# A change to a kernel

A Trainium2 kernel in Tile. Each change is traced through the code before it is run; then its result is given, and at the end why.

## The inputs

From the reference program:

~~~python
D_MODEL = 1024
BATCH = 1
SEQ = 256
DEPTH = 2
CHUNK = 64
Q_BLOCK = 128
N_GROUPS = 4
GROUP_WIDTH = D_MODEL // N_GROUPS
D_MIX = N_GROUPS * GROUP_WIDTH
HEAD_DIM = 64
N_HEADS_G = GROUP_WIDTH // HEAD_DIM
DIFF_D = HEAD_DIM // 2
Q_LORA = 256
KV_LORA = 128
QK_NOPE = 64
QK_ROPE = 32
V_HEAD = HEAD_DIM
ROPE_THETA = 10000.0
IDX_HEADS = 8
IDX_DIM = 32
TOPK_MAX = 256
BAND_CHUNKS = 8
REL_CLIP = 128
D_FF = 2816
N_EXPERTS = 8
TOP_K = 2
D_FF_EXPERT = 3584
N_DENSE = (DEPTH + 1) // 2
N_MOE = DEPTH // 2
EPS = 1e-6
IN_LAYOUT = (
    ('a_q', N_HEADS_G * 2 * DIFF_D), ('a_k', N_HEADS_G * 2 * DIFF_D), ('a_v', N_HEADS_G * 2 * DIFF_D),
    ('b_qd', Q_LORA), ('b_kvd', KV_LORA), ('b_kr', QK_ROPE),
    ('c_q', GROUP_WIDTH), ('c_k', GROUP_WIDTH), ('c_v', GROUP_WIDTH),
    ('c_qi', IDX_HEADS * IDX_DIM), ('c_ki', IDX_DIM), ('c_wi', IDX_HEADS),
    ('d_q', GROUP_WIDTH), ('d_k', GROUP_WIDTH), ('d_v', GROUP_WIDTH),
)
DEPTH_2 = 1
GRID_W = 64
CTX_LEN = 256
def setup_inputs(seed=0):
    out = dict(first_inputs(seed))
    for name, value in second_inputs(seed + 1).items():
        if name != "x":
            out[name + "_2"] = value
    return out
def setup_inputs(seed=0):
    import zlib
    import numpy as np
    out = dict(_drawn_inputs(seed))
    spreads = {}
    factors = {'diff_lambda': 3.683,
     'mla_q_norm_g': 8.0,
     'mla_kv_norm_g': 3.783,
     'band_rel_bias': 3.748,
     'norm_mix_2': 8.0,
     'norm_ffn_2': 8.0,
     'qk_conv_b_2': 200.0,
     'mlstm_norm_2': 30.576,
     'attn_sink_2': 8.0,
     'ffn_conv_b_2': 23.379}
    for name, (base, spread) in spreads.items():
        noise = np.random.default_rng([zlib.crc32(name.encode()), seed]).standard_normal(out[name].shape)
        drawn = base * np.exp(spread * noise) if base else spread * noise
        out[name] = jnp.asarray(drawn.astype(out[name].dtype))
    for name, factor in factors.items():
        out[name] = (out[name] * factor).astype(out[name].dtype)
    return out
~~~

## The kernel

This version passes the check below. Parts that the changes do not touch are left out, as marked.

~~~python
import math
from contextlib import ExitStack
import numpy as np
import concourse.bass as bass
import concourse.tile as tile
from concourse import mybir
F32 = mybir.dt.float32
F32R = mybir.dt.float32r
I32 = mybir.dt.int32
U32 = mybir.dt.uint32
BF16 = mybir.dt.bfloat16
AF = mybir.ActivationFunctionType
OP = mybir.AluOpType
AX = mybir.AxisListType
PSUM = bass.MemoryType.PSUM
P = 128
D = 1024
S = 256
KD = D // P
EPS = 1e-6
NEG = -1e30
HD = 64
D_FF = 2816
N_E = 8
F_E = 3584
CUT_PRIO = 500
# ... lines 27 to 32 stand in the diff
COLS = {}
_n = 0
for _name, _w in (("c", 8), ("c_2", 8), ("c_ctx", 8),
                  ("mixg0", 8), ("mixg1", 8), ("ffng0", 8), ("ffng1", 8), ("mixg2", 8), ("ffng2", 8),
                  ("adab0", 48), ("adab1", 48), ("adab2", 48), ("fng1", 8), ("fng2", 8),
                  ("mlag0", 3), ("mlag1", 3),
# ... lines 39 to 44 left out
for _name, _w in (("ident", 128), ("dist", 256), ("ropeb", 256), ("tri", 128), ("iota", 128)):
# ... lines 46 to 48 left out
class Kern:
    def __init__(self, ctx, tc, a, dbg=None):
        self.fillers, self.hold = [], []
        self.ctx, self.tc, self.nc, self.a, self.dbg = ctx, tc, tc.nc, a, dbg or {}
        pool = lambda name, bufs, **k: ctx.enter_context(tc.tile_pool(name=name, bufs=bufs, **k))
        self.cp = pool("consts", 1)
        self.raws = pool("raws", RAWS)
        self.sp = pool("split", 4)
        self.wk = pool("work", 2)
        self.sm = pool("small", 4)
        self.ps = pool("ps", 2, space=PSUM)
        self.b1c = ExitStack()
        self.b1 = self.b1c.enter_context(tc.tile_pool(name="b1", bufs=1))
# ... lines 62 to 65 left out
    def mm(self):
        return self.ps.tile([P, 512], F32, name="mm")
    def big(self):
        return self.ps.tile([P, 1024], F32, name="big")
    def sml(self):
        return self.ps.tile([P, 512], F32, name="sml")
    def raw(self, a, b):
        t = self.raws.tile([P, 2048], F32, name="raw")
        return t[:, :a * b].rearrange("p (a b) -> p a b", a=a)
    def load_cols(self, w, c0, c1):
        v = self.raw(8, c1 - c0)
        self.nc.sync.dma_start(v, w[:, c0:c1].rearrange("(k p) c -> p k c", p=P))
        return v
    def load_rows(self, w, r0, nk, c0=0, c1=D):
        v = self.raw(nk, c1 - c0)
        self.nc.sync.dma_start(v, w[r0:r0 + nk * P, c0:c1].rearrange("(k p) c -> p k c", p=P))
        return v
# ... lines 83 to 94 stand in the diff
        if axis == "c":
            n = min(1024 // a, b)
            for c0 in range(0, b, n):
                u = self.hilo(a, n)
                self.cut(*u, src[:, :, c0:c0 + n])
                units.append(u)
            def get(k, c0, c1):
                u = units[c0 // n]
                c = c0 // n * n
                return [t[:, k, c0 - c:c1 - c] for t in u]
        else:
            n = max(1, 1024 // b)
            for k0 in range(0, a, n):
                u = self.hilo(min(n, a - k0), b)
                self.cut(*u, src[:, k0:k0 + n, :])
                units.append(u)
            def get(k, c0, c1):
                return [t[:, k % n, c0:c1] for t in units[k // n]]
        return get
# ... lines 114 to 116 left out
    def mm3_T(self, out, w, X, c0, c1, k0=0, nk=KD, start=True, stop=True):
        xh, xl = X
        mm = self.nc.tensor.matmul
        for k in range(nk):
            wh, wl = w(k, c0, c1)
            mm(out, wh, xh[:, k0 + k, :], start=start and k == 0, stop=False)
            mm(out, wh, xl[:, k0 + k, :], start=False, stop=False)
            mm(out, wl, xh[:, k0 + k, :], start=False, stop=stop and k == nk - 1)
    def mm3_N(self, out, w, X, t0, c0, c1, k0=0, nk=KD, start=True, stop=True):
        xh, xl = X
        mm = self.nc.tensor.matmul
        for k in range(nk):
            wh, wl = w(k, c0, c1)
            mm(out, xh[:, k0 + k, t0:t0 + P], wh, start=start and k == 0, stop=False)
            mm(out, xh[:, k0 + k, t0:t0 + P], wl, start=False, stop=False)
            mm(out, xl[:, k0 + k, t0:t0 + P], wh, start=False, stop=stop and k == nk - 1)
    def rsqrt(self, m, scale):
        nc = self.nc
        n = m.shape[1]
        x = self.tiny(16)[:, :n]
        ti = self.tiny(16, I32)[:, :n]
        y = self.tiny(16)[:, :n]
        t = self.tiny(16)[:, :n]
        nc.vector.tensor_scalar(x, m, scale, EPS, op0=OP.mult, op1=OP.add)
        nc.vector.tensor_scalar(ti, x.bitcast(I32), 1, None, op0=OP.logical_shift_right)
        nc.vector.tensor_scalar(y.bitcast(I32), ti, -1.0, float(0x5F3759DF), op0=OP.mult, op1=OP.add)
        for _ in range(3):
            nc.vector.tensor_mul(t, y, y)
            nc.vector.scalar_tensor_tensor(t, t, -0.5, x, op0=OP.mult, op1=OP.mult)
            nc.vector.scalar_tensor_tensor(y, t, 1.5, y, op0=OP.add, op1=OP.mult)
        return y
    def rsqrt2(self, x):
        nc = self.nc
        ti, y, h, u = self.tiny(2, I32), self.tiny(2), self.tiny(2), self.tiny(2)
        nc.vector.tensor_scalar(ti, x.bitcast(I32), 1, None, op0=OP.logical_shift_right)
        nc.vector.tensor_scalar(y.bitcast(I32), ti, -1.0, float(0x5F3759DF), op0=OP.mult, op1=OP.add)
        nc.vector.tensor_scalar(h, x, -0.5, None, op0=OP.mult)
        for _ in range(3):
            for b in range(2):
                yb, ub = y[:, b:b + 1], u[:, b:b + 1]
                nc.vector.tensor_scalar(ub, h[:, b:b + 1], yb, yb, op0=OP.mult, op1=OP.mult)
            for b in range(2):
                yb, ub = y[:, b:b + 1], u[:, b:b + 1]
                self.rs_end = nc.vector.tensor_scalar(yb, ub, 1.5, yb, op0=OP.add, op1=OP.mult)
        return y
# ... lines 162 to 164 left out
    def prologue(self):
        nc, a, cp = self.nc, self.a, self.cp
        self.cols = cp.tile([P, N_COLS], F32, name="cols")
# ... lines 168 to 172 left out
        self.ident = self.const[:, CONST["ident"][0]:CONST["ident"][1]]
        self.tri = self.const[:, CONST["tri"][0]:CONST["tri"][1]]
        self.iota = self.const[:, CONST["iota"][0]:CONST["iota"][1]]
        self.ones = cp.tile([P, P], F32, name="ones")
        nc.vector.memset(self.ones, 1.0)
        self.zeros = cp.tile([P, P], BF16, name="zeros")
        nc.vector.memset(self.zeros, 0.0)
        self.eb = cp.tile([P, 2, 2], F32, name="eb")
        nc.vector.memset(self.eb, 0.0)
        for b in range(2):
            nc.vector.memset(self.eb[:, b, b:b + 1], 1.0)
        sc = cp.tile([P, 24], F32, name="silu_c")
        nc.scalar.activation(sc, self.cols[:, 0:24], AF.Silu)
        self.cstat = []
        for l in range(2):
            t = cp.tile([P, 8, 32], F32, name=f"cstat{l}")
# ... lines 189 to 200 left out
        self.mod = [cp.tile([P, 6, 8], F32, name=f"mod{l}") for l in range(3)]
        self.modc = cp.tile([P, 2, 8], F32, name="modc")
        self.xT = cp.tile([P, KD, S], F32, name="xT")
        self.flip(x, self.xT)
    def flip(self, x, out):
        nc = self.nc
        for q in range(2):
            pt = self.big().rearrange("p (k t) -> p k t", k=4)
            for k in range(4):
                for b in range(2):
                    d0 = (4 * q + k) * P
                    nc.tensor.transpose(pt[:, k, b * P:(b + 1) * P], x[:, b, d0:d0 + P], self.ident)
            nc.scalar.activation(out[:, 4 * q:4 * q + 4, :], pt, AF.Copy)
    def ada_row(self, l, j):
        nc, a = self.nc, self.a
        w = a["ada_w"][l] if l < 2 else a["w_ada_2"][0]
        st = self.cstat[0 if l < 2 else 1]
        ps = self.sml()
        for kk in range(2):
            v = self.load_rows(w, kk * 512, 4, j * 512, (j + 1) * 512)
            for g in range(4):
                nc.tensor.matmul(ps[32 * g:32 * g + 32, :], st[:, 4 * kk + g, :], v[:, g, :],
                                 start=kk == 0, stop=kk == 1)
        row = self.wk.tile([P, 512], F32, name="arow")
        nc.scalar.activation(row, ps, AF.Copy)
        return row
    def fill(self, n=1):
        for _ in range(n):
            if self.fillers:
                self.fillers.pop(0)()
    def fill_all(self):
        self.fill(len(self.fillers))
    def plan(self, l, parts):
        for p in parts:
            for hf in range(2):
                self.fillers.append(lambda l=l, p=p, hf=hf: self.ada_cols(l, p, hf))
    def ada_cols(self, l, part, hf):
        nc = self.nc
        n = 2 if l == 2 and part < 2 else 1
        row = self.ada_row(l, 2 * part + hf)
        pt = self.sml()
        for b in range(4):
            nc.tensor.transpose(pt[:, b * P:(b + 1) * P], row[:, b * P:(b + 1) * P], self.ident)
        pt = pt.rearrange("p (b g r) -> p b g r", b=4, g=4)
        cs = slice(hf * 4, hf * 4 + 4)
        bias = self.col(f"adab{l}", part * 8 + hf * 4, 4)
        for t in range(n):
            m = (self.mod[l], self.modc)[t][:, part, cs]
            nc.vector.tensor_reduce(m, pt[:, :, :, t], axis=AX.X, op=OP.add)
            nc.vector.tensor_add(m, m, bias)
# ... lines 251 to 284 stand in the diff
        hi, lo = self.b8(), self.b8()
        for k in range(KD):
            t = self.tk()
            nc.vector.scalar_tensor_tensor(t, x[:, k, :], sc[:, k:k + 1], RS, op0=OP.mult, op1=OP.mult)
            nc.scalar.activation(hi[:, k, :], t, AF.Identity, bias=sh[:, k:k + 1])
            nc.vector.scalar_tensor_tensor(lo[:, k, :], t, sh[:, k:k + 1], hi[:, k, :], op0=OP.add, op1=OP.subtract)
        return hi, lo
    def next_norm(self, sc, sh):
        X = []
        return X, lambda st: X.extend(self.norm_out(self.xT, self.stat_rs(st), sc, sh))
    def b8(self):
        return self.wk.tile([P, KD, S], F32R, name="b8", bufs=4)
    def tiny(self, n, dt=F32):
        return self.sm.tile([P, 16], dt, name="tiny", bufs=32)[:, :n]
    def t4(self, pool, shape):
        return pool.tile(shape, F32, name="t4", bufs=self.nb[0])
    def t2(self, pool, shape):
        return pool.tile(shape, F32, name="t2", bufs=self.nb[1])
    def t1(self, pool, shape):
        return pool.tile(shape, F32, name="t1", bufs=self.nb[2])
    def projT(self, src, X, n=256, ps=None, wide=False):
        w = self.split(src, "c")
        if wide:
            ps = self.big()
        ps = (self.mm() if ps is None else ps).rearrange("p (a t) -> p a t", a=2)[:, :, :S]
# ... lines 310 to 312 left out
    def projN(self, src, X):
        w = self.split(src, "k")
        ps = self.mm().rearrange("p (a t) -> p a t", a=2)
        for b in range(2):
            self.mm3_N(ps[:, b, :src.shape[2]], w, X, b * P, 0, src.shape[2])
        return ps
    def evac(self, pool, ps, name, scale=None, eng="act", bufs=None):
        t = self.t2(pool, [P, 2, S])
        if eng == "act":
            self.nc.scalar.activation(t, ps, AF.Copy, scale=1.0 if scale is None else scale)
        elif scale is None:
            self.nc.vector.tensor_copy(t, ps)
        else:
            self.nc.vector.tensor_scalar(t, ps, scale, None, op0=OP.mult)
        return t
    def soft_pv(self, at, src, L, nm, v, kt, b, order=(0, 2, 1, 3), scale=None):
        nc = self.nc
        nb = L // P
        s = self.tiny(4)
        e = self.t4(at, [P, 4, S])[:, :, :L]
        for j in range(4):
            nc.scalar.activation(e[:, j, :], src[:, j, :], AF.Exp, bias=nm[:, j:j + 1],
                                 scale=1.0 if scale is None else scale, accum_out=s[:, j:j + 1])
        r = self.tiny(4)
# ... lines 337 to 340 left out
        for c in range(nb):
            pt = self.sml().rearrange("p (h q) -> p h q", h=4)
            for h in range(4):
                nc.tensor.transpose(pt[:, h, :], e[:, order.index(h), c * P:(c + 1) * P], self.ident)
            nc.scalar.activation(PT[:, c], pt, AF.Copy)
        po = self.sml()[:, :S].rearrange("p (a q) -> p a q", a=2)
# ... lines 347 to 351 left out
    def qk4(self, q, k, b, L):
        pl = self.big().rearrange("p (r a s) -> p r a s", r=2, a=2)[:, :, :, :L]
        for a in range(2):
            for r in range(2):
                rows = slice(64 * r, 64 * r + 64)
# ... lines 357 to 368 left out
    def proj_c(self, at, l, X, ld):
# ... lines 370 to 373 left out
        src = kw_w[:, :, None, 0:32].to_broadcast([P, 8, 4, 32])
# ... lines 375 to 440 left out
        self.nc.vector.tensor_reduce(nm, lg, axis=AX.X, op=OP.max, negate=True)
        self.soft_pv(at, lg, L, nm, v, kt, b)
    def attn_d(self, at, l, p):
# ... lines 444 to 447 left out
        src = bass.AP(tensor=rb.tensor, offset=rb.offset + l * 4 * w, ap=[[1, P], [w, 4], [1, S]])
# ... lines 449 to 459 left out
    def attn_a(self, at, l, p):
# ... lines 461 to 464 left out
        lv = sv[:, 64:192].rearrange("p (a b c) -> p a b c", a=2, b=2)
# ... lines 466 to 468 left out
        nc.vector.tensor_reduce(d2, pr, axis=AX.X, op=OP.add)
# ... lines 470 to 476 left out
        for b in (1, 0):
# ... lines 478 to 512 left out
            sq = self.t1(at, [P, 4, 64])
# ... lines 514 to 517 left out
            rs = self.rsqrt(ms, 1.0 / 64)
# ... lines 519 to 524 left out
    def proj_b(self, at, l, X, ld):
# ... lines 526 to 536 left out
        sq = [self.t1(at, [P, S]) for _ in range(3)]
# ... lines 538 to 563 left out
    def up_b(self, at, p):
        nc = self.nc
        sq, qn, kvd, kB, uq, ukv, gq, tab = p
# ... lines 567 to 574 left out
        rs = self.rsqrt(ms, 1.0 / 128)
        sq2 = self.tiny(2)
        nc.vector.tensor_scalar(sq2, rs[:, 0:2], 96 ** -0.5, None, op0=OP.mult)
        nsq = self.tiny(2)
        nc.vector.tensor_scalar(nsq, sq2, -1.0, None, op0=OP.mult)
        pb = self.sml()
        for b in range(2):
            dg = self.t1(at, [P, P])
            nc.vector.tensor_scalar(dg, self.ident, rs[:, 2 + b:3 + b], None, op0=OP.mult)
            nc.tensor.matmul(pb[:, b * P:(b + 1) * P], self.ones, dg, start=True, stop=True)
# ... lines 585 to 587 left out
        pu = self.big().rearrange("p (h t) -> p h t", h=4)
# ... lines 589 to 591 left out
        nc.scalar.activation(qB[0:64], pu[0:64], AF.Copy)
        rt = self.t4(at, [96, 4, S])
        nc.vector.tensor_mul(qB[64:96], pu[64:96], tab[64:96, None, :].to_broadcast([32, 4, S]))
        nc.vector.tensor_mul(rt[64:96], pu[96:128], tab[96:128, None, :].to_broadcast([32, 4, S]))
        nc.vector.tensor_add(qB[64:96], qB[64:96], rt[64:96])
        pu = self.big().rearrange("p (h t) -> p h t", h=4)
        for h in range(4):
            nc.tensor.matmul(pu[0:64, h, :], ukv[:, h, 0:64], kvn, start=True, stop=True)
        nc.scalar.activation(kB[0:64], pu[0:64], AF.Copy)
        v = self.t2(at, [P, 2, S])
        pv = self.mm().rearrange("p (a t) -> p a t", a=2)
        for b in range(2):
            nc.tensor.matmul(pv[:, b, :], kvn[:, b * P:(b + 1) * P], ukv[:, :, 64:128], start=True, stop=True)
        nc.scalar.activation(v, pv, AF.Copy)
        return qB, kB, v, sq2, nsq
    def attn_b(self, at, p):
        nc = self.nc
        qB, kB, v, sq2, nsq = p
        for b in (1, 0):
            L = (b + 1) * P
            pl = self.big().rearrange("p (h s) -> p h s", h=4)[:, :, :L]
# ... lines 613 to 615 left out
            nm = self.tiny(4)
            nc.vector.tensor_reduce(nm, pl, axis=AX.X, op=OP.max)
            nc.vector.tensor_scalar(nm, nm, nsq[:, b:b + 1], None, op0=OP.mult)
            self.soft_pv(at, pl, L, nm, v, 2, b, order=(0, 1, 2, 3), scale=sq2[:, b:b + 1])
    def out_proj(self, w, X, nk, gate, then, pair=False):
        nc = self.nc
        def group(k0):
            if pair and k0 >= 4:
                v = self.raw(2, D)
# ... lines 625 to 627 left out
                return k0, self.split(v, "k"), X
            return k0, self.split(self.load_rows(w, k0 * P, 2), "k"), X
        ys = self.open_rows()
        for k0 in range(0, nk - 4, 2):
            self.rows_mm(ys, [group(k0)], False)
        self.last_rows(ys, [group(k0) for k0 in range(nk - 4, nk, 2)], gate, then)
    def open_rows(self):
        bs = [self.big() for _ in range(2)]
        ys = [t[:, i * 512:(i + 1) * 512].rearrange("p (i t) -> p i t", i=2) for t in bs for i in range(2)]
        for y in ys:
            self.nc.tensor.matmul(y, self.zeros, self.zeros[:, 0:1, None].to_broadcast([P, 2, S]),
                                  start=True, stop=False)
        return ys
    def rows_mm(self, ys, groups, stop, us=range(4)):
        for u in us:
            for i in range(2):
                c0 = (2 * u + i) * P
                for n, (k0, sp, X) in enumerate(groups):
                    self.mm3_T(ys[u][:, i, :], sp, X, c0, c0 + P, k0=k0, nk=2, start=False,
                               stop=stop and i == 1 and n == len(groups) - 1)
    def last_rows(self, ys, groups, gate, then):
        st = []
# ... lines 650 to 665 stand in the diff
        self.oT = (self.b8(), self.b8())
        self.nb = (6, 8, 8)
        with self.tc.tile_pool(name=f"at{l}", bufs=2) as at:
            def ld(c0, n=256):
                v = self.load_cols(w, c0, c0 + n)
                self.fill()
                return v
            T = lambda c, sc=None: self.evac(at, self.projT(ld(c), X), "t", scale=sc)
# ... lines 674 to 693 left out
    def ffn0(self, X, then):
        nc, a = self.nc, self.a
        w1, w3, w2 = a["ffn_w1"][0], a["ffn_w3"][0], a["ffn_w2"][0]
        def up(fp, f):
            v1 = self.load_cols(w1, f * 256, (f + 1) * 256)
            v3 = self.load_cols(w3, f * 256, (f + 1) * 256)
            v2 = self.load_rows(w2, f * 256, 2)
            self.fill()
            pa = self.projT(v1, X, wide=f == 0)
            pb = self.projT(v3, X, ps=self.sml())
            return self.act_mul(fp, pa, pb, AF.Silu), v2
        self.ffn(up, self.mod[0][:, 5, :], then)
    def ffn(self, up, gate, then):
        nf = D_FF // 256
        with self.tc.tile_pool(name="ff", bufs=2) as fp:
            prev = []
            for f in range(nf):
                prev.append(up(fp, f))
                if f == 0:
                    ys = self.open_rows()
                if len(prev) == 2 and f < nf - 1:
                    h, v = prev.pop(0)
                    self.rows_mm(ys, [(0, self.split(v, "k"), h)], False)
            self.last_rows(ys, [(0, self.split(v, "k"), h) for h, v in prev], gate, then)
    def moe_route(self, mp):
        nc, a = self.nc, self.a
        mod = self.mod[1]
        tok = lambda t: t.rearrange("p k t -> p (k t)").rearrange("p (b d) -> p b d", b=2)
        rw = mp.tile([P, KD, N_E], F32, name="router", bufs=1)
        nc.gpsimd.dma_start(rw, a["moe_router"][0].rearrange("(k p) e -> p k e", p=P))
        mx = mp.tile([P, 2, 8], F32, name="mx", bufs=1)
        ix = mp.tile([P, 2, 8], U32, name="ix", bufs=1)
        ixf = mp.tile([P, 2, 2], F32, name="ixf", bufs=1)
        oh = mp.tile([P, 2, 2, N_E], F32, name="oh", bufs=1)
# ... lines 728 to 733 stand in the diff
            sc, sh = mod[:, 4, :], mod[:, 3, :]
# ... lines 735 to 754 stand in the diff
            for b in range(2):
# ... lines 756 to 761 stand in the diff
            nc.vector.reciprocal(g[:, 2, :], g[:, 2, :])
            nc.vector.tensor_mul(g[:, 3, :], g[:, 1, :], g[:, 2, :])
            for b in range(2):
                nc.vector.tensor_scalar(comb[:, b, :], oh[:, b, 0, :], g[:, 2, b:b + 1], None, op0=OP.mult)
# ... lines 766 to 797 stand in the diff
        for b in range(2):
            for i in range(2):
                nc.vector.tensor_scalar(Sm[:, b, i, :], self.iota, pos[:, b, 2 * pair + i:2 * pair + i + 1], None,
                                        op0=OP.is_equal)
        Sf = Sm.bitcast(F32)
        n = 4 if first else 2
        XT = [[mp.tile([P, KD, P], F32R, name=n, bufs=3) for n in ("XTh", "XTl")] for _ in range(2)]
        for j, X in enumerate((Xh, Xl)):
            for k2 in range(KD // n):
                pg = (self.big() if first else self.mm()).rearrange("p (k s) -> p k s", k=n)
# ... lines 808 to 811 left out
                for i in range(2):
                    out, src = XT[i][j][:, n * k2:n * k2 + n, :], pg[:, :, i * P:(i + 1) * P]
                    if first and i == 1:
                        nc.vector.tensor_copy(out, src)
                    else:
                        nc.scalar.activation(out, src, AF.Copy)
        ST, gs = [], []
        for i in range(2):
            pt = self.sml()
            for b in range(2):
                nc.tensor.transpose(pt[:, b * P:(b + 1) * P], Sf[:, b, i, :], self.ident)
            for b in range(2):
                nc.tensor.matmul(pt[:, S:S + 1], Sf[:, b, i, :], self.comb[:, b, 2 * pair + i:2 * pair + i + 1],
                                 start=b == 0, stop=b == 1)
            st = mp.tile([P, S], F32R, name="ST", bufs=3)
            nc.vector.tensor_copy(st, pt[:, :S])
            gg = mp.tile([P, 1], F32, name="gs", bufs=4)
            nc.vector.tensor_copy(gg, pt[:, S:S + 1])
# ... lines 830 to 845 stand in the diff
                    self.exp_down(ys, nch, *prev)
                    if prev[1] == nch - 1:
# ... lines 848 to 870 stand in the diff
        nc.scalar.activation(h, ps[0], AF.Silu)
        nc.vector.tensor_mul(h, h, ps[1])
        pt = self.big()[:, :512].rearrange("p (k s) -> p k s", k=4)
        for k in range(4):
            nc.tensor.transpose(pt[:, k, :], h[:, k * P:(k + 1) * P], self.ident)
        hh = mp.tile([P, 4, P], F32R, name="hTh")
        hl = mp.tile([P, 4, P], F32R, name="hTl")
        nc.scalar.activation(hh, pt, AF.Copy)
        nc.vector.tensor_sub(hl, pt, hh)
        return hh, hl
    def exp_down(self, ys, nch, e, c, h):
        if c == 0:
            ys[e] = self.big()
        y = ys[e]
        for k in range(0, 4, 2):
            sp = self.split(self.load_rows(self.a["moe_w2"][0, e], c * 512 + k * P, 2), "k")
            for hf in range(2):
                self.mm3_N(y[:, hf * 512:(hf + 1) * 512], sp, h, 0, hf * 512, (hf + 1) * 512, k0=k, nk=2,
                           start=c == 0 and k == 0, stop=c == nch - 1 and k == 2)
    def exp_out(self, mp, y, gs):
        nc = self.nc
        yh = mp.tile([P, D], F32R, name="yh", bufs=1)
        yl = mp.tile([P, D], F32R, name="yl", bufs=1)
        for i in range(2):
            cs = slice(i * 512, (i + 1) * 512)
            nc.scalar.activation(yh[:, cs], y[:, cs], AF.Copy, scale=gs)
            nc.vector.scalar_tensor_tensor(yl[:, cs], y[:, cs], gs, yh[:, cs], op0=OP.mult, op1=OP.subtract)
        return yh, yl
    def exp_scatter(self, ST, ev, st=None):
        nc = self.nc
        for u in range(4):
            p = self.mm().rearrange("p (i t) -> p i t", i=2)
            with self.tc.manual_schedule(engines={nc.tensor.engine}):
                for i in range(2):
# ... lines 905 to 913 stand in the diff
        nc.scalar.activation(g, pa, func)
        nc.vector.tensor_mul(g, g, pb)
        hh = fp.tile([P, 2, S], F32R, name="ffh")
        hl = fp.tile([P, 2, S], F32R, name="ffl")
# ... lines 918 to 927 stand in the diff
        w = a["w_in_2"][0]
        def ld(c0, n=256):
            v = self.load_cols(w, c0, c0 + n)
            self.fill()
            return v
        mod = self.mod[2]
        C = self.C
        with self.tc.high_priority(offset=NORM_PRIO):
            RS = self.stat_rs(st)
# ... lines 937 to 944 stand in the diff
            self.nb = (0, 2, 0)
            c2 = bp.tile([P, 3 * P + 2 * S + 2], F32, name="const2")
            nc.gpsimd.dma_start(c2, a["const2"])
            self.maskU, self.maskL, self.perm = c2[:, 0:P], c2[:, P:2 * P], c2[:, 2 * P:3 * P]
            self.cos2, self.sin2 = c2[:, 3 * P:3 * P + S], c2[:, 3 * P + S:3 * P + 2 * S]
            gbc = c2[:, 3 * P + 2 * S:3 * P + 2 * S + 1]
            sink = bp.tile([P, 8], F32, name="sink")
            nc.gpsimd.dma_start(sink, a["attn_sink_2"].to_broadcast([P, 8]))
            mg = bp.tile([P, 512], F32, name="mg")
            nc.gpsimd.dma_start(mg, a["mlstm_norm_2"].to_broadcast([P, 512]))
            gates = self.mlstm_gates(ld(2048, 16), C, X, gbc)
            h = bp.tile([P, 2, 4, P], F32, name="h")
            for i in range(2):
# ... lines 958 to 961 left out
                wv = self.split(ld(1024 + 256 * i), "k")
                for j, Y in enumerate((C, X)):
                    ps = self.mm().rearrange("p (b h d) -> p b h d", b=2, h=2)
                    for b in range(2):
                        self.mm3_N(ps[:, b], wv, Y, b * P, 0, 256)
                    for b in range(2):
                        nc.scalar.activation(v[:, 2 * j + b, :, 0:P], ps[:, b], AF.Copy)
# ... lines 969 to 972 left out
                nc.vector.tensor_mul(og, og, mg[:, None, i * 256:(i + 1) * 256].to_broadcast([P, 2, 256]))
# ... lines 974 to 976 left out
            for i in range(2):
                wq = self.raw(8, 256)
# ... lines 979 to 983 left out
            for b in range(2):
                pt = self.sml().rearrange("p (k q) -> p k q", k=4)
                for hd in range(4):
                    nc.tensor.transpose(pt[:, hd, :], h[:, b, hd, :], self.ident)
# ... lines 988 to 992 left out
    def mlstm_gates(self, wg, C, X, gbc):
# ... lines 994 to 997 left out
        for j, r in enumerate((0, 64, 32, 96)):
            self.cut(vh[:, :, r:r + 4], vl[:, :, r:r + 4], wg[:, :, 4 * j:4 * j + 4])
        ps = self.mm()
        for j, Y in enumerate((C, X)):
            self.mm3_T(ps[:, j * S:(j + 1) * S], self.pair(vh, vl), Y, 0, P)
        r0, r1 = [bp.tile([P, 4, S], F32, name="E", bufs=4).rearrange("p (a b) t -> p a (b t)", a=2)[0:64] for _ in range(2)]
        li, fr, lf, z = r0[:, 0, :], r0[:, 1, :], r1[:, 0, :], r1[:, 1, :]
        nc.vector.tensor_scalar(li, ps[0:64], gbc[0:64], None, op0=OP.add)
        gb2 = bp.tile([64, 1], F32, name="gb2")
        nc.vector.tensor_copy(gb2, gbc[64:128])
        nc.vector.tensor_scalar(fr, ps[64:128], gb2, None, op0=OP.add)
        nc.scalar.activation(lf, fr, AF.Abs)
        nc.scalar.activation(lf, lf, AF.Exp, scale=-1.0)
# ... lines 1011 to 1068 left out
    def mlstm_head(self, hd, q, k, v, gates, h):
        nc, bp = self.nc, self.bp
        cols, nM = gates
        st = self.big().rearrange("p (s t) -> p s t", s=4)
# ... lines 1073 to 1110 left out
    def mlstm_merge(self, h, og, i):
# ... lines 1112 to 1117 left out
        rs = self.rsqrt(ss, 1.0 / P)
        for n, (tb, t) in enumerate(hs):
            hv = h[:, tb, 2 * i + t, :]
# ... lines 1121 to 1135 left out
    def attn_kv(self, src, C, X):
# ... lines 1137 to 1146 left out
        for j, Y in enumerate((C, X)):
            for b in range(2):
                self.mm3_N(pv[:, 2 * j + b, :], w, Y, b * P, P, 2 * P)
        nc.scalar.activation(va, pv, AF.Copy)
        return K, va
    def attn_q(self, src, X, t0, qa):
        nc = self.nc
        ps = self.mm().rearrange("p (a t) -> p a t", a=2)
        sv = src.rearrange("p k (g i d) -> p k i g d", g=2, i=2)
        for i in range(2):
# ... lines 1157 to 1160 left out
            nc.scalar.activation(u, ps[:, i, :], AF.Copy, scale=64 ** -0.5)
            self.rope2(qa[:, t0 + i, :], u)
    def win_attn(self, b, qa, K, va, sink):
        nc, bp = self.nc, self.bp
        po = self.mm().rearrange("p (i q) -> p i q", i=4)
        sk = sink.rearrange("p (g i) -> p i g", g=2)
        for i in range(4):
            pl = self.big().rearrange("p (g s) -> p g s", g=2)
            for g in range(2):
                rows = slice(64 * g, 64 * g + 64)
# ... lines 1171 to 1173 left out
            nc.vector.tensor_add(pl[:, :, off:off + P], pl[:, :, off:off + P], mask[:, None, :].to_broadcast([P, 2, P]))
            mx = self.tiny(2)
            nc.vector.tensor_reduce(mx, pl, axis=AX.X, op=OP.max)
            nc.vector.tensor_max(mx, mx, sk[:, i, :])
            nm = self.tiny(2)
            nc.vector.tensor_scalar(nm, mx, -1.0, None, op0=OP.mult)
            es = self.tiny(2)
            nc.vector.tensor_add(es, nm, sk[:, i, :])
            nc.scalar.activation(es, es, AF.Exp)
            s = self.tiny(2)
            e = bp.tile([P, 2, 512], F32, name="E", bufs=4)
# ... lines 1185 to 1190 left out
            PT = bp.tile([P, 2, 4, P], F32, name="E", bufs=4)
            for g in range(2):
                pt = self.sml().rearrange("p (c q) -> p c q", c=4)
                for c in range(4):
                    nc.tensor.transpose(pt[:, c, :], e[:, g, c * P:(c + 1) * P], self.ident)
                nc.scalar.activation(PT[:, g], pt, AF.Copy)
# ... lines 1197 to 1201 left out
    def ffn2(self, X, then):
        nc, a = self.nc, self.a
        wu, wd = a["w_up_2"][0], a["w_down_2"][0]
        def up(fp, f):
            va = self.load_cols(wu, f * 256, (f + 1) * 256)
            vv = self.load_cols(wu, D_FF + f * 256, D_FF + (f + 1) * 256)
            v2 = self.load_rows(wd, f * 256, 2)
            pa = self.projT(va, X, wide=f == 0)
            pb = self.projT(vv, X, ps=self.sml())
# ... lines 1211 to 1214 left out
                self.conv3(u[:, i:i + 1, :], pa[:, i:i + 1, :], None, taps, self.col("fcb", t, 1))
            return self.act_mul(fp, u, pb, AF.Gelu_apprx_tanh), v2
        self.ffn(up, self.mod[2][:, 5, :], then)
    def finish(self):
        nc = self.nc
        out = self.a["out"].rearrange("o (b p) d -> b p (o d)", p=P)
        g = self.col("fng2")
        def then(st):
            m = self.tiny(2)
            nc.vector.tensor_scalar(m, st[0][:, 0:2], 1.0 / D, EPS, op0=OP.mult, op1=OP.add)
            rs = self.rsqrt2(m)
            xg = self.raw(8, S)
            for k in range(KD):
                nc.scalar.activation(xg[:, k, :], self.xT[:, k, :], AF.Copy, scale=g[:, k:k + 1])
            for b in range(2):
                pt = self.big()
                o = self.raw(2, 512)
                for i in range(2):
                    for k in range(4 * i, 4 * i + 4):
                        nc.tensor.transpose(pt[:, k * P:(k + 1) * P], xg[:, k, b * P:(b + 1) * P], self.ident)
                    src = pt[:, i * 512:(i + 1) * 512]
                    if i:
                        nc.scalar.activation(o[:, i, :], src, AF.Copy, scale=rs[:, b:b + 1])
                    else:
                        nc.vector.tensor_scalar(o[:, i, :], src, rs[:, b:b + 1], None, op0=OP.mult)
                nc.sync.dma_start(out[b], o.rearrange("p i d -> p (i d)"))
        return then
def body(tc, a, dbg=None, stop=None):
    with ExitStack() as ctx:
        k = Kern(ctx, tc, a, dbg)
        k.prologue()
        mod = lambda l, i: k.mod[l][:, i, :]
# ... lines 1247 to 1249 left out
        X = k.norm_out(k.xT, k.stats(k.xT), mod(0, 1), mod(0, 0))
        k.mix(0, X)
        X, then = k.next_norm(mod(0, 4), mod(0, 3))
        k.out_proj(a["w_out"][0], k.oT, KD, mod(0, 2), then)
        k.tap("xm0", k.xT)
        k.plan(1, (0, 1, 3, 4, 2))
        X2, then = k.next_norm(mod(1, 1), mod(1, 0))
        k.ffn0(X, then)
        k.fill_all()
        k.tap("x0", k.xT)
        k.plan(1, (5,))
        k.plan(2, (0, 1, 3, 4))
        k.mix(1, X2)
# ... lines 1263 to 1269 stand in the diff
        k.mix2(st)
        X, then = k.next_norm(mod(2, 4), mod(2, 3))
        k.out_proj(a["w_out_2"][0], k.oT, KD, mod(2, 2), then, pair=True)
        k.ffn2(X, k.finish())
def pack(inp):
    f = lambda n: np.asarray(inp[n])
    colv = lambda v: np.ascontiguousarray(np.asarray(v).reshape(-1, P).T)
    parts = {"c": colv(f("c")[0]), "c_2": colv(f("c_2")[0]), "c_ctx": colv(f("c_ctx_2"))}
    for l in range(2):
# ... lines 1279 to 1282 left out
    for l in range(3):
        b = f("ada_b")[l] if l < 2 else f("b_ada_2")[0]
        parts[f"adab{l}"] = np.concatenate([colv(b[j * D:(j + 1) * D]) for j in range(6)], 1)
# ... lines 1286 to 1292 left out
    put = lambda n, v: cst.__setitem__((slice(None), slice(*CONST[n])), v)
    put("ident", np.eye(P, dtype=np.float32))
# ... lines 1295 to 1302 left out
    put("tri", (t < np.arange(P)[None, :]).astype(np.float32))
# ... lines 1304 to 1310 left out
    pos = np.arange(S)
    d = np.arange(P) % 64
    coord = np.where((d < 32)[:, None], (pos // 64)[None, :], (pos % 64)[None, :]).astype(np.float32)
# ... lines 1314 to 1316 left out
    for j, r in enumerate((0, 64, 32, 96)):
# ... lines 1318 to 1323 left out
    for n in ("x", "ada_w", "ada_b", "w_ada_2", "b_ada_2", "w_in", "w_out", "mla_w_uq", "mla_w_ukv",
              "ffn_w1", "ffn_w3", "ffn_w2",
              "moe_router", "moe_w1", "moe_w3", "moe_w2", "ctx_2", "w_in_2",
# ... lines 1327 to 1329 left out
def kernel(**inputs):
# ... lines 1331 to 1337 left out
    aps["out"] = nc.dram_tensor("out_0_dram", (1, S, D), F32, kind="ExternalOutput").ap()
# ... lines 1339 to 1342 left out
~~~

## The check

Each version is built for the chip and then run in the instruction-level simulator with its race detector on. The run must end, and the outputs must be finite and agree with the reference within bounds. A version can fail by a data race, a semaphore race, a deadlock, NaN or inf, wrong values, a read of memory that it has not written, or a refusal by the build. The simulator fills memory that was never written with NaN and refuses most reads of bytes that still belong to an earlier tile. Tile gives a tile its slot at its first write; tiles of one tag take their slots in the order in which the code first writes them, while other ready work may be reordered; a deadlock over slots is found when the kernel is built.

## Change 1, to the kernel above

~~~diff
--- before.py
+++ after.py
@@ -27,6 +27,8 @@
 HOLD = 4
 NORM_PRIO = 2000
 RAWS = 8
+AHEAD = 6
+TK = 3
 A_Q, A_K, A_V, B_QD, B_KVD, B_KR = 0, 256, 512, 768, 1024, 1152
 C_Q, C_K, C_V, C_QI, C_KI, C_WI = 1184, 1440, 1696, 1952, 2208, 2240
 D_Q, D_K, D_V = 2248, 2504, 2760
@@ -83,12 +85,16 @@
     def hilo(self, a, b):
         return tuple(self.sp.tile([P, 1024], F32R, name=n)[:, :a * b].rearrange("p (a b) -> p a b", a=a) for n in ("hi", "lo"))
     def cut(self, hv, lv, src):
+        hold = self.hold.pop() if self.hold else ()
         with self.tc.high_priority(offset=CUT_PRIO):
-            self.nc.scalar.activation(hv, src, AF.Copy)
-            with ExitStack() as st:
-                if self.hold:
-                    st.enter_context(self.tc.issue_after(self.hold.pop().ins))
-                self.nc.vector.tensor_sub(lv, src, hv)
+            for i, out in enumerate((hv, lv)):
+                with ExitStack() as st:
+                    if hold:
+                        st.enter_context(self.tc.issue_after(hold[i].ins))
+                    if i == 0:
+                        self.nc.scalar.activation(hv, src, AF.Copy)
+                    else:
+                        self.nc.vector.tensor_sub(lv, src, hv)
     def split(self, src, axis):
         a, b = src.shape[1], src.shape[2]
         units = []
@@ -251,34 +257,30 @@
             if part in (1, 4):
                 g = self.col(("mixg" if part == 1 else "ffng") + str(l), hf * 4, 4)
                 nc.vector.scalar_tensor_tensor(m, m, 1.0, g, op0=OP.add, op1=OP.mult)
-    def stat_add(self, st, u, x):
-        nc = self.nc
-        if u == 0:
+    def stat_add(self, st, k, x):
+        nc = self.nc
+        if k == 0:
             st.append(self.sml())
-        sq = self.wk.tile([P, 2, S], F32, name="arow")
-        nc.scalar.activation(sq, x, AF.Square)
-        for i in range(2):
-            for b in range(2):
-                nc.tensor.matmul(st[0][:, 0:2], sq[:, i, b * P:(b + 1) * P], self.eb[:, b, :],
-                                 start=u == 0 and i == 0 and b == 0, stop=u == 3 and i == 1 and b == 1)
+        sq = self.tk()
+        self.sq_end = nc.scalar.activation(sq, x, AF.Square)
+        for b in range(2):
+            nc.tensor.matmul(st[0][:, 0:2], sq[:, b * P:(b + 1) * P], self.eb[:, b, :],
+                             start=k == 0 and b == 0, stop=k == KD - 1 and b == 1)
     def stat_rs(self, st):
         nc = self.nc
         m = self.tiny(2)
         nc.vector.tensor_scalar(m, st[0][:, 0:2], 1.0 / D, EPS, op0=OP.mult, op1=OP.add)
         rs = self.rsqrt2(m)
-        dg = self.tk().rearrange("p (b t) -> p b t", b=2)
-        nc.vector.tensor_scalar(dg[:, 0, :], self.ident, rs[:, 0:1], None, op0=OP.mult)
-        nc.scalar.activation(dg[:, 1, :], self.ident, AF.Copy, scale=rs[:, 1:2])
         RS = st[0][:, S:]
         for b in range(2):
-            nc.tensor.matmul(RS[:, b * P:(b + 1) * P], self.ones, dg[:, b, :], start=True, stop=True)
+            nc.tensor.matmul(RS[:, b * P:(b + 1) * P], rs[:, b:b + 1].to_broadcast([P, P]), self.ident, start=True, stop=True)
         return RS
     def tk(self):
-        return self.wk.tile([P, S], F32, name="tk", bufs=3)
+        return self.wk.tile([P, S], F32, name="tk", bufs=TK)
     def stats(self, x):
         st = []
-        for u in range(4):
-            self.stat_add(st, u, x[:, 2 * u:2 * u + 2, :])
+        for k in range(KD):
+            self.stat_add(st, k, x[:, k, :])
         return self.stat_rs(st)
     def norm_out(self, x, RS, sc, sh):
         nc = self.nc
@@ -650,16 +652,17 @@
         for u in range(4):
             self.rows_mm(ys, groups, True, (u,))
             with self.tc.high_priority(offset=NORM_PRIO):
-                self.gated(u, ys[u], gate)
-                self.stat_add(st, u, self.xT[:, 2 * u:2 * u + 2, :])
+                self.gated(u, ys[u], gate, st)
         with self.tc.high_priority(offset=NORM_PRIO):
             then(st)
-        self.hold = [self.rs_end] * HOLD
-    def gated(self, u, y, gate):
+        self.hold = [(self.sq_end, self.rs_end)] * HOLD
+    def gated(self, u, y, gate, st=None):
         for i in range(2):
             k = 2 * u + i
             self.nc.vector.scalar_tensor_tensor(self.xT[:, k, :], y[:, i, :], gate[:, k:k + 1], self.xT[:, k, :],
                                                 op0=OP.mult, op1=OP.add)
+            if st is not None:
+                self.stat_add(st, k, self.xT[:, k, :])
     def mix(self, l, X):
         nc, a = self.nc, self.a
         w = a["w_in"][l]
@@ -728,6 +731,9 @@
         sel = mp.tile([P, 2, N_E], F32, name="selm", bufs=1)
         g = mp.tile([P, 4, 2], F32, name="g", bufs=1)
         comb = mp.tile([P, 2, N_E], F32, name="comb", bufs=1)
+        pos = mp.tile([P, 2, N_E], F32, name="pos", bufs=1)
+        cnt = mp.tile([P, 1], F32, name="cnt", bufs=1)
+        cnti = mp.tile([P, 1], I32, name="cnti", bufs=1)
         XX = []
         def then(st):
             RS = self.stat_rs(st)
@@ -735,20 +741,12 @@
             hn = self.wk.tile([P, KD, S], F32, name="b8", bufs=4)
             XX.extend((tok(self.b8()), tok(self.b8())))
             lg = [self.mm()[:, :N_E] for _ in range(2)]
-            px = [self.big() for _ in range(2)]
             for k in range(KD):
                 t = self.tk()
                 nc.vector.scalar_tensor_tensor(t, self.xT[:, k, :], sc[:, k:k + 1], RS, op0=OP.mult, op1=OP.mult)
                 nc.scalar.activation(hn[:, k, :], t, AF.Identity, bias=sh[:, k:k + 1])
                 for b in range(2):
                     nc.tensor.matmul(lg[b], hn[:, k, b * P:(b + 1) * P], rw[:, k, :], start=k == 0, stop=k == KD - 1)
-                for b in range(2):
-                    nc.tensor.transpose(px[b][:, k * P:(k + 1) * P], hn[:, k, b * P:(b + 1) * P], self.ident)
-                if k % 4 == 3:
-                    cs = slice((k - 3) * P, (k + 1) * P)
-                    for b in range(2):
-                        nc.scalar.activation(XX[0][:, b, cs], px[b][:, cs], AF.Copy)
-                        nc.vector.tensor_sub(XX[1][:, b, cs], px[b][:, cs], XX[0][:, b, cs])
             for b in range(2):
                 nc.vector.max_with_indices(mx[:, b, :], ix[:, b, :], lg[b])
             nc.vector.tensor_copy(ixf, ix[:, :, 0:2])
@@ -756,6 +754,24 @@
                 for j in range(2):
                     nc.vector.tensor_scalar(oh[:, b, j, :], self.iota[:, :N_E], ixf[:, b, j:j + 1], None, op0=OP.is_equal)
             nc.vector.tensor_add(sel, oh[:, :, 0, :], oh[:, :, 1, :])
+            pp = self.mm()[:, :24].rearrange("p (b e) -> p b e", b=3)
+            nc.tensor.matmul(pp[:, 0, :], self.tri, sel[:, 0, :], start=True, stop=True)
+            nc.tensor.matmul(pp[:, 1, :], self.ones, sel[:, 0, :], start=True, stop=False)
+            nc.tensor.matmul(pp[:, 1, :], self.tri, sel[:, 1, :], start=False, stop=True)
+            nc.tensor.matmul(pp[:, 2, :], self.ones, sel[:, 0, :], start=True, stop=False)
+            nc.tensor.matmul(pp[:, 2, :], self.ones, sel[:, 1, :], start=False, stop=True)
+            nc.vector.tensor_reduce(cnt, pp[:, 2, :], axis=AX.X, op=OP.max)
+            nc.vector.tensor_copy(cnti, cnt)
+            nc.vector.tensor_scalar(pos, sel, -1024.0, 1024.0, op0=OP.mult, op1=OP.add)
+            nc.vector.tensor_add(pos, pos, pp[:, 0:2, :])
+            for b in range(2):
+                px = self.big()
+                for i in range(2):
+                    cs = slice(i * 512, (i + 1) * 512)
+                    for k in range(4 * i, 4 * i + 4):
+                        nc.tensor.transpose(px[:, k * P:(k + 1) * P], hn[:, k, b * P:(b + 1) * P], self.ident)
+                    nc.scalar.activation(XX[0][:, b, cs], px[:, cs], AF.Copy)
+                    nc.vector.tensor_sub(XX[1][:, b, cs], px[:, cs], XX[0][:, b, cs])
             nc.vector.tensor_sub(g[:, 0, :], mx[:, :, 1], mx[:, :, 0])
             nc.scalar.activation(g[:, 1, :], g[:, 0, :], AF.Exp)
             nc.vector.tensor_scalar(g[:, 2, :], g[:, 1, :], 1.0, None, op0=OP.add)
@@ -766,32 +782,24 @@
                 nc.vector.scalar_tensor_tensor(comb[:, b, :], oh[:, b, 1, :], g[:, 3, b:b + 1], comb[:, b, :],
                                                op0=OP.mult, op1=OP.add)
         self.comb = comb
-        return (XX, sel), then
+        return (XX, pos, cnti), then
     def moe(self, mp, routed, during):
-        nc, a = self.nc, self.a
-        (Xh, Xl), sel = routed
-        with self.tc.high_priority(offset=NORM_PRIO):
-            pp = self.mm()[:, :24].rearrange("p (b e) -> p b e", b=3)
-            nc.tensor.matmul(pp[:, 0, :], self.tri, sel[:, 0, :], start=True, stop=True)
-            nc.tensor.matmul(pp[:, 1, :], self.ones, sel[:, 0, :], start=True, stop=False)
-            nc.tensor.matmul(pp[:, 1, :], self.tri, sel[:, 1, :], start=False, stop=True)
-            nc.tensor.matmul(pp[:, 2, :], self.ones, sel[:, 0, :], start=True, stop=False)
-            nc.tensor.matmul(pp[:, 2, :], self.ones, sel[:, 1, :], start=False, stop=True)
-            pos = mp.tile([P, 2, N_E], F32, name="pos", bufs=1)
-            nc.vector.tensor_scalar(pos, sel, -1024.0, 1024.0, op0=OP.mult, op1=OP.add)
-            nc.vector.tensor_add(pos, pos, pp[:, 0:2, :])
-            cnt = mp.tile([P, 1], F32, name="cnt", bufs=1)
-            nc.vector.tensor_reduce(cnt, pp[:, 2, :], axis=AX.X, op=OP.max)
-            cnti = mp.tile([P, 1], I32, name="cnti", bufs=1)
-            nc.vector.tensor_copy(cnti, cnt)
-        half = N_E // 2
-        self.experts(mp, Xh, Xl, pos, 0, half)
+        nc = self.nc
+        (Xh, Xl), pos, cnti = routed
+        self.ahead = [self.load_rows(*self.up_rows(0, *c)) for c in self.up_order()[:AHEAD]]
+        self.hold = []
         n = nc.values_load(cnti[0:1, 0:1], min_val=0, max_val=S)
         with self.tc.If(n > P):
+            keep, self.ahead = self.ahead, []
             pos2 = mp.tile([P, 2, N_E], F32, name="pos2", bufs=1)
             nc.vector.tensor_scalar(pos2, pos, -float(P), None, op0=OP.add)
-            self.experts(mp, Xh, Xl, pos2, 0, N_E)
-        return self.experts(mp, Xh, Xl, pos, half, N_E, during)
+            self.experts(mp, Xh, Xl, pos2)
+            self.ahead = keep
+        return self.experts(mp, Xh, Xl, pos, during)
+    def up_order(self):
+        return [(c, j, hf) for c in range(F_E // 512) for j in range(2) for hf in range(2)]
+    def up_rows(self, e, c, j, hf):
+        return self.a["moe_w3" if j else "moe_w1"][0, e], hf * 512, 4, c * 512, (c + 1) * 512
     def moe_gather(self, mp, Xh, Xl, pos, pair, first=False):
         nc = self.nc
         Sm = mp.tile([P, 2, 2, P], F32R, name="S", bufs=1)
@@ -830,16 +838,16 @@
             ST.append(st)
             gs.append(gg)
         return XT, ST, gs
-    def experts(self, mp, Xh, Xl, pos, e0, e1, during=None):
+    def experts(self, mp, Xh, Xl, pos, during=()):
         nch = F_E // 512
         G, ys, todo = {}, {}, []
         def gather(pair):
             XT, ST, gs = self.moe_gather(mp, Xh, Xl, pos, pair, pair == 0)
             for i in range(2):
                 G[2 * pair + i] = XT[i], ST[i], gs[i]
-        gather(e0 // 2)
+        gather(0)
         prev = None
-        for e in range(e0, e1):
+        for e in range(N_E):
             for c in range(nch):
                 h = self.exp_up(mp, e, c, G[e][0])
                 if prev is not None:
@@ -848,23 +856,24 @@
                         todo.append((G[prev[0]][1], self.exp_out(mp, ys.pop(prev[0]), G[prev[0]][2])))
                 if c == 1 and todo:
                     self.exp_scatter(*todo.pop())
-                if c == 3 and e % 2 == 1 and e < e1 - 1:
+                if c == 3 and e % 2 == 1 and e < N_E - 1:
                     gather((e + 1) // 2)
-                if c == 3 and e == e1 - 2 and during:
-                    during()
+                if c == 3 and e >= N_E - 3 and during:
+                    during.pop(0)()
                 prev = e, c, h
         self.exp_down(ys, nch, *prev)
-        st = [] if during else None
+        st = []
         with self.tc.high_priority(offset=NORM_PRIO):
             self.exp_scatter(G[prev[0]][1], self.exp_out(mp, ys.pop(prev[0]), G[prev[0]][2]), st)
         return st
     def exp_up(self, mp, e, c, XT):
         nc, a = self.nc, self.a
         ps = []
-        for j, w in enumerate((a["moe_w1"][0, e], a["moe_w3"][0, e])):
+        for j in range(2):
             p = self.sml() if j else self.mm()
             for hf in range(2):
-                sp = self.split(self.load_rows(w, hf * 512, 4, c * 512, (c + 1) * 512), "k")
+                v = self.ahead.pop(0) if self.ahead else self.load_rows(*self.up_rows(e, c, j, hf))
+                sp = self.split(v, "k")
                 self.mm3_N(p, sp, XT, 0, 0, 512, k0=4 * hf, nk=4, start=hf == 0, stop=hf == 1)
             ps.append(p)
         h = mp.tile([P, 512], F32, name="h")
@@ -905,9 +914,7 @@
                     cs = slice((2 * u + i) * P, (2 * u + i + 1) * P)
                     for n, y in enumerate(ev):
                         nc.tensor.matmul(p[:, i, :], y[:, cs], ST, start=n == 0, stop=n == 1)
-            self.gated(u, p, self.mod[1][:, 5, :])
-            if st is not None:
-                self.stat_add(st, u, self.xT[:, 2 * u:2 * u + 2, :])
+            self.gated(u, p, self.mod[1][:, 5, :], st)
     def act_mul(self, fp, pa, pb, func):
         nc = self.nc
         g = fp.tile([P, 2, S], F32, name="ffg")
@@ -918,10 +925,12 @@
         nc.scalar.activation(hh, g, AF.Copy)
         nc.vector.tensor_sub(hl, g, hh)
         return hh, hl
+    def ctx_load(self):
+        self.ctx2 = self.raw(2, D)
+        self.nc.sync.dma_start(self.ctx2, self.a["ctx_2"].rearrange("o (b p) d -> p (o b) d", p=P))
     def ctx_norm(self):
-        x, xT = self.raw(2, D), self.raw(8, S)
-        self.nc.sync.dma_start(x, self.a["ctx_2"].rearrange("o (b p) d -> p (o b) d", p=P))
-        self.flip(x, xT)
+        xT = self.raw(8, S)
+        self.flip(self.ctx2, xT)
         self.C = self.norm_out(xT, self.stats(xT), self.modc[:, 1, :], self.modc[:, 0, :])
     def mix2(self, st):
         nc, a = self.nc, self.a
@@ -937,8 +946,7 @@
             st, g = [], self.col("fng1")
             for k in range(KD):
                 nc.vector.scalar_tensor_tensor(self.xT[:, k, :], self.xT[:, k, :], g[:, k:k + 1], RS, op0=OP.mult, op1=OP.mult)
-                if k % 2:
-                    self.stat_add(st, k // 2, self.xT[:, k - 1:k + 1, :])
+                self.stat_add(st, k, self.xT[:, k, :])
             X = self.norm_out(self.xT, self.stat_rs(st), mod[:, 1, :], mod[:, 0, :])
         with self.tc.tile_pool(name="b2", bufs=1) as bp:
             self.bp = bp
@@ -1263,7 +1271,7 @@
         with tc.tile_pool(name="moe", bufs=2) as mp:
             routed, then = k.moe_route(mp)
             k.out_proj(a["w_out"][1], k.oT, KD, mod(1, 2), then)
-            st = k.moe(mp, routed, k.ctx_norm)
+            st = k.moe(mp, routed, [k.ctx_load, k.ctx_norm])
         k.b1c.close()
         k.tap("x1", k.xT)
         k.plan(2, (2, 5))
~~~

### Trace

1. The diff in order:
   - Constants `AHEAD = 6` and `TK = 3`.
   - `cut`: each pop of `hold` is now a pair, one entry for the ScalarE copy and one for the VectorE subtract.
   - `stat_add`: per column block k, with its square in tag `tk`, not `arow`.
   - `stat_rs`: the broadcast matmul takes a step-0 `rs` as stationary and `ident` as moving; the `dg` tile goes.
   - `last_rows`, `gated`: the stat calls move inside `gated`.
   - `moe_route`: `pos`, `cnt`, `cnti`, `pp` move in, and the transposes into `px` move behind them.
   - `moe`: six raws loaded ahead, `hold` cleared, the If first, then one run over eight experts.
   - `experts`, `exp_up`: full range, `during` as a list, loads taken from `ahead`.
   - `exp_scatter`, `ctx_load`/`ctx_norm`, `mix2` and the body follow suit.

2. Hold pairs. `self.hold = [(self.sq_end, self.rs_end)] * HOLD` gives four pairs. `hold[0]` is a `nc.scalar.activation` result and gates the activation; `hold[1]` is a `nc.vector.tensor_scalar` result and gates the subtract, so engines match. Is either name unset? `gated(u, ys[u], gate, st)` runs `stat_add` for k=0..7 before the assignment, and every `then` calls `rsqrt2` (through `stat_rs`, or directly in `finish`). Both exist. In `ffn0` the four pops fall on two cuts of v1 and two of v3 (n = min(1024//8, 256) = 128). Each edge points to an instruction earlier in the code, and nothing needed by Square k=7 comes from those later cuts, so no cycle forms.

3. Can a hold point across the If? `self.hold = []` stands before the If, and no cut lies between `out_proj` and it. The If body's final `exp_scatter` overwrites `sq_end` with an instruction inside the If, but `hold` is next filled in the following `last_rows`, after eight new Squares. Closed.

4. Statistics. k=0, b=0 has start true; k=3 accumulates without start; k=7, b=1 has stop. That is 16 matmuls into `st[0][:, 0:2]`, `eb[:, b, :]` choosing the column, as before with four u of two i. In `tk`, three slots: k=3 waits for the k=0 matmuls, which need only the k=0 square. `norm_out` takes `tk` after all eight, and `stat_rs` takes none. No slot is held by something that awaits a later one. `gated` updates `xT[:, k, :]` before its Square reads it.

5. RS. The matmul computes `lhsT.T @ rhs`: out[m, n] = sum over p of rs[p]·ident[p, n] = rs[n]. The old form, ones times diag(rs), gives the same row on every partition. Operands are F32 from SBUF with 128 partitions in dim 0; step 0 lies in the free dimension. A zero-step moving operand already appears in `open_rows`. Does the start flag hurt? The Trainium skill's PSUM page says first_mm clears bits over the bank, not data; the statistic's group has ended and its VectorE read precedes `rs`, so RS halves at columns 256..383 and 384..511 both survive.

6. PSUM in `then` of `moe_route`. Banks: mm 2×1, big 2×2, sml 2×1, eight in all. `st` holds one sml, `lg` both mm. `pp = self.mm()` is a third mm: does it wait on itself? Its first matmul needs `sel`, which needs `ixf`, which needs both `max_with_indices` reads, the last reads of `lg`. The slot frees. The two output rows u of each `ys` big are read by `gated` earlier, so each `px` finds a slot, and the second needs nothing from the first beyond its own evacuation.

7. `pp` groups share one bank: 0 single; 1 start then add; 2 start then add. Group 1 has both matmuls before group 2's start clears bits. All read one `sel` and the constants, ready together, in code order. `pos` takes `pp[:, 0:2, :]`, [128,2,8]; `cnt` reduces `pp[:, 2, :]`, [128,8]. Writers precede readers.

8. `b8`, four slots: `hn`, then `XX[0]`, `XX[1]` are three, after `oT` has been read by every `rows_mm`. `hn` is F32 and stays through the transposes. Later `C` needs two: four in total even if XX still held two, with `hn` free.

9. The ahead loads. `up_order()[:6]` is (0,0,0),(0,0,1),(0,1,0),(0,1,1),(1,0,0),(1,0,1). The second `experts` runs e=0: `exp_up(0,0)` pops four, `exp_up(0,1)` pops two for j=0, then loads j=1 afresh. `exp_down` between uses `load_rows`, never `ahead`. `up_rows` gives (w, hf*512, 4, c*512, (c+1)*512), matching `load_rows`. Order and data agree.

10. Six of eight raws stay live across the If. Can its body starve? `keep, self.ahead = self.ahead, []` makes it load for itself; slots come from the free pool, two remain. Each load there is split at once and its cuts free it, so one live raw per step suffices; `during` is `()`, so no ctx raw joins. Raws before the If belong to `out_proj` groups whose cuts precede. No deadlock in code order. The six are first written before the If body's raws and read afterwards, so none is overwritten.

11. In the If, `st = []` now always runs `stat_add`: one sml and eight `tk`, written and dropped. No reader waits and the slot releases. xT values are untouched by it.

12. Expert arithmetic: main pass positions 0..127, If pass `pos - 128`. Both add into `xT`, so doing the If first changes only rounding order. Each expert once per pass: 0..7. `gather` at e=1,3,5 c=3 fills pairs 1..3; XTh needs two new plus the odd expert's own, three slots. `first` is pair 0, before any `ys` exists in that call, so its two bigs are free.

13. `during`: e=5 c=3 pops `ctx_load`, e=6 c=3 pops `ctx_norm`, e=7 finds the list empty. `ctx2` is thus written before `flip` reads it, one raw held for seven chunks, out of eight with `ahead` empty. At e=6, `ys[6]` holds one big and `flip` uses the other in turn.

14. `mix2`: RS in one sml, new `st` in the other, two slots; per-k scaling precedes its Square. SBUF growth is nil: `tk` keeps three buffers and the moved tiles only change place.

15. Weighing. The riskiest new access is the If body's raw loads beside six live tiles; `keep, self.ahead = self.ahead, []` and one raw at a time within two free slots close it. Second is the step-0 stationary, whose values check and whose layout stays within dim 0 partitions. No fault is found; the forecast is a pass, with some doubt about builder behaviour on held slots around an If.

Verdict before the run: it passes the check (chance of passing: 83 in 100).

### Result

The version deadlocked.

~~~text
DeadlockException: Deadlock detected!
Tile raw_6785 (needed by I-6710, BassTileConditionalBlock from kernel.py::792) is waiting for a slot of tag 'raw' (without tag= or offset=, a tile's tag is its name) of pool 'raws' (bufs=8); only 6 of that tag's slots are held (by raw_6684, raw_6686, raw_6688, raw_6690, raw_6692, raw_6694), but this control-flow block can't start until as many are free as its body uses.
If the tiles on a line above must be live at the same time, raise bufs= for their tag or give some of them another tag.
  line 1347, in kernel: with tile.TileContext(nc) as tc:
~~~

## Trying a fix

The message says that the conditional block cannot start: six of the eight slots of tag `raw` are held, and the block wants as many free at once as its body uses. The six are the change's `self.ahead` loads, written before `tc.If(n > P)` and read only by the second `experts`, behind the block. Emptying `self.ahead` inside the If makes every load there a new tile of tag `raw`; the body therefore takes more than the two free slots, although one live tile at a time would do. No slot frees until the block has run. A repair that leaves the six loads held across the If must keep the body within `RAWS - AHEAD` slots. Cycling two tile objects inside it does so, keeps all six early loads and costs no SBUF; a separate tag would need extra space, and a later prefetch would undo the change.

~~~diff
--- before.py
+++ after.py
@@ -51,5 +51,5 @@
 class Kern:
     def __init__(self, ctx, tc, a, dbg=None):
-        self.fillers, self.hold = [], []
+        self.fillers, self.hold, self.spare = [], [], []
         self.ctx, self.tc, self.nc, self.a, self.dbg = ctx, tc, tc.nc, a, dbg or {}
         pool = lambda name, bufs, **k: ctx.enter_context(tc.tile_pool(name=name, bufs=bufs, **k))
@@ -73,5 +73,9 @@
         return self.ps.tile([P, 512], F32, name="sml")
     def raw(self, a, b):
-        t = self.raws.tile([P, 2048], F32, name="raw")
+        if self.spare:
+            t = self.spare.pop(0)
+            self.spare.append(t)
+        else:
+            t = self.raws.tile([P, 2048], F32, name="raw")
         return t[:, :a * b].rearrange("p (a b) -> p a b", a=a)
     def load_cols(self, w, c0, c1):
@@ -794,5 +798,7 @@
             pos2 = mp.tile([P, 2, N_E], F32, name="pos2", bufs=1)
             nc.vector.tensor_scalar(pos2, pos, -float(P), None, op0=OP.add)
+            self.spare = [self.raws.tile([P, 2048], F32, name="raw") for _ in range(RAWS - AHEAD)]
             self.experts(mp, Xh, Xl, pos2)
+            self.spare = []
             self.ahead = keep
         return self.experts(mp, Xh, Xl, pos, during)
~~~

The body now names two `raw` tiles, and 6 + 2 = 8 slots. Each load in the body is cut before the next one in code order, so a tile is rewritten only behind the cuts that read it, and Tile tracks that dependency. `during` is empty there, so nothing else keeps a raw. Remaining risks are how the builder treats many rewrites of one tile inside the block, and another tag held across the If that this deadlock hid. SBUF totals do not change. Chance of passing: 84 in 100.

The patched version passed the check.

The pass confirms that six held tiles and a body naming two fit in the eight slots; the patched version was not run on a chip, and whether the run entered the If is not shown. The patch cures the fault and keeps the six early loads. It gives up load depth inside the If: every load there must wait for the cuts of the load two before it. The printed code shows no other place to mend.

## Why change 1 failed

What decided here is what the message states: the block "can't start until as many are free as its body uses". The unpatched body makes 336 loads, four per `exp_up` and two per `exp_down` over 8 experts of 7 chunks. The exact number of slots demanded is not printed; it exceeds two. The kernel before the change was protected because no raw loaded before its If was read after it.

On a chip. The build stops while the instructions are being ordered, so no program exists and nothing reaches a chip.

The trace in hindsight. Step 10 asked the right question and closed it wrongly: "slots come from the free pool, two remain", "so one live raw per step suffices". It assumed that tiles inside the If take and return slots one by one, as straight code does. A Tile If is scheduled as one discrete unit, and the `raw` slots that this body needs must be free before it starts. The printed order showed the rest: six loads, the If, then the readers, with `keep` and `self.ahead = keep` only moving Python references and freeing nothing. The patched version makes two slots enough by letting the body name only two tiles. Step 15 repeated the closure, though it named the right place as riskiest.

Step 9 has a small slip: it puts an `exp_down` between the two `exp_up` calls that drain `ahead`. At e=0, c=0 `prev` is None, so the first `exp_down` follows `exp_up` of c=1. The data order it concluded still stands.

The other counts recheck: six `ahead` entries, four `hold` pairs, eight PSUM banks, three `XTh` slots. No second fault showed in the run.

To carry over. When a change loads tiles before a Tile If and reads them after it, count the slots left of that tag against what the If's whole body uses; a body that makes a new tile for each load and frees them one at a time does not lower the need to the few left over, while a body that rewrites a fixed few tiles does.
